# A change to a kernel

A Trainium2 kernel in Tile. Each change is traced through the code before it is run; then its result is given, and at the end why.

## The inputs

From the reference program:

~~~python
D_MODEL = 1024
BATCH = 1
SEQ = 512
DEPTH = 2
CHUNK = 64
HEAD_DIM = 64
N_MIX_HEADS = D_MODEL // HEAD_DIM
MEM_HEADS = 4
SELF_HEADS = N_MIX_HEADS - MEM_HEADS
SWA_KV_HEADS = 3
SWA_GROUP = SELF_HEADS // SWA_KV_HEADS
WINDOW = 128
WINDOW_CHUNKS = WINDOW // CHUNK
ROT_DIM = HEAD_DIM // 4
ROT_HALF = ROT_DIM // 2
ROPE_THETA = 500000.0
FOX_BLOCK = 128
MEM_LEN = 256
D_FF = ((8 * D_MODEL // 3 + 127) // 128) * 128
N_EXPERTS = 8
TOP_K = 2
EXPERT_BLOCK = 128
LN_EPS = 1e-5
NEG = -1e30
ATTN_SCALE = HEAD_DIM ** -0.5
DN_ALPHA = (2.0 * DEPTH) ** 0.25
DN_BETA = (8.0 * DEPTH) ** -0.25
N_SWA_LAYERS = (DEPTH + 1) // 2
N_FOX_LAYERS = DEPTH // 2
SWA_IN = (SELF_HEADS + 2 * SWA_KV_HEADS + MEM_HEADS) * HEAD_DIM
FOX_IN = (3 * SELF_HEADS + MEM_HEADS) * HEAD_DIM + SELF_HEADS
kernel_name = "hybrid_swa_fox_memxattn_deepnorm_moe"
_drawn_inputs = setup_inputs
def setup_inputs(seed: int = 0) -> dict:
    key = jax.random.key(seed)
    ks = jax.random.split(key, 20)
    nrm = jax.random.normal
    f32 = jnp.float32
    x = nrm(ks[0], (BATCH, SEQ, D_MODEL), f32)
    mem = nrm(ks[1], (BATCH, MEM_LEN, D_MODEL), f32)
    offset = jax.random.randint(ks[2], (BATCH, 1), 0, 1 << 16, dtype=jnp.int32)
    positions = offset + jnp.arange(SEQ, dtype=jnp.int32)[None, :]
    sd = D_MODEL ** -0.5
    sf = D_FF ** -0.5
    return {
        "x": x,
        "mem": mem,
        "positions": positions,
        "w_in_swa": nrm(ks[3], (N_SWA_LAYERS, D_MODEL, SWA_IN), f32) * sd,
        "attn_sinks": nrm(ks[4], (N_SWA_LAYERS, SELF_HEADS), f32) * 0.5,
        "w_in_fox": nrm(ks[5], (N_FOX_LAYERS, D_MODEL, FOX_IN), f32) * sd,
        "b_forget": jax.random.uniform(ks[6], (N_FOX_LAYERS, SELF_HEADS), f32, 1.0, 4.0),
        "w_mem_kv": nrm(ks[7], (DEPTH, D_MODEL, 2 * MEM_HEADS * HEAD_DIM), f32) * sd,
        "w_out": nrm(ks[8], (DEPTH, D_MODEL, D_MODEL), f32) * sd * DN_BETA,
        "ln_attn_g": 1.0 + 0.02 * nrm(ks[9], (DEPTH, D_MODEL), f32),
        "ln_attn_b": 0.02 * nrm(ks[10], (DEPTH, D_MODEL), f32),
        "w_ffn_in": nrm(ks[11], (N_SWA_LAYERS, D_MODEL, 2 * D_FF), f32) * sd,
        "w_ffn_out": nrm(ks[12], (N_SWA_LAYERS, D_FF, D_MODEL), f32) * sf * DN_BETA,
        "w_router": nrm(ks[13], (N_FOX_LAYERS, D_MODEL, N_EXPERTS), f32) * sd,
        "b_router": 0.01 * nrm(ks[14], (N_FOX_LAYERS, N_EXPERTS), f32),
        "w_exp_in": nrm(ks[15], (N_FOX_LAYERS, N_EXPERTS, D_MODEL, 2 * D_FF), f32) * sd,
        "w_exp_out": nrm(ks[16], (N_FOX_LAYERS, N_EXPERTS, D_FF, D_MODEL), f32) * sf * DN_BETA,
        "ln_ffn_g": 1.0 + 0.02 * nrm(ks[17], (DEPTH, D_MODEL), f32),
        "ln_ffn_b": 0.02 * nrm(ks[18], (DEPTH, D_MODEL), f32),
    }
def setup_inputs(seed=0):
    import zlib
    import numpy as np
    out = dict(_drawn_inputs(seed))
    spreads = {}
    factors = {'attn_sinks': 39.954, 'b_router': 3.446}
    for name, (base, spread) in spreads.items():
        noise = np.random.default_rng([zlib.crc32(name.encode()), seed]).standard_normal(out[name].shape)
        drawn = base * np.exp(spread * noise) if base else spread * noise
        out[name] = __import__('jax').numpy.asarray(drawn.astype(out[name].dtype))
    for name, factor in factors.items():
        out[name] = (out[name] * factor).astype(out[name].dtype)
    return out
~~~

## The kernel

This version passes the check below. Parts that the changes do not touch are left out, as marked.

~~~python
import math
from contextlib import ExitStack
import concourse.bass as bass
import concourse.tile as tile
from concourse import mybir
from concourse._compat import with_exitstack
FT = mybir.dt.float32
BF = mybir.dt.bfloat16
FH = mybir.dt.float16
I32 = mybir.dt.int32
AF = mybir.ActivationFunctionType
OP = mybir.AluOpType
AX = mybir.AxisListType
PSUM = bass.MemoryType.PSUM
D = 1024
S = 512
NT = S // 128
KD = D // 128
FF = 2816
KF = FF // 128
HD = 64
# ... lines 22 to 24 left out
NEXP = 8
ALPHA = 4.0 ** 0.25
# ... lines 27 to 36 left out
SW = 256.0
SX = 4.0
SM = 16.0
SA = 16.0
SQ = 8.0
SV = 8.0
SP = 4096.0
SG = 32768.0
DS = 1.0 / (SX * SW)
# ... lines 46 to 52 stand in the diff
CMAX = max(CAP)
FAR = 4096.0
NRAW = 3
PN = 2
# ... lines 57 to 63 stand in the diff
FOXC = "vv vv q k hh h h - hh h h - hh h h - h h h h h h h h - - o o o oo -"
BO = "m0mm1m23"
NHL = 7
LAG = 1
LEAD = 4
QUADS = KF // 4
KG = ((0, 8), (8, 7), (15, 7))
class Weights:
    only = 0
    def __init__(self, nc, raw, hl):
        self.nc, self.raw, self.hl = nc, raw, hl
        self.first, self.chunks = [0], []
# ... lines 76 to 78 left out
        self.deep, self.more = None, 0
# ... lines 80 to 82 left out
        self.deep, self.more = pool, n
    def add(self, *parts):
        for src, n in parts:
# ... lines 86 to 89 left out
    def load(self):
        while self.dma < len(self.chunks):
# ... lines 92 to 102 left out
            t = c[2] = pool.tile([128, CHUNK], FT, name="raw", bufs=NRAW if pool is self.raw else self.more)
            src = c[0]() if callable(c[0]) else c[0]
# ... lines 105 to 109 left out
        self.only = self.dma + n
        self.load()
        self.only = 0
    def upper(self, force):
# ... lines 114 to 120 left out
            c[3] = [self.hl.tile([128, CHUNK], FH, name=n) for n in ("wh", "wl")]
# ... lines 122 to 129 left out
        self.wait.append((t[:, p:e], h[:, p:e], l[:, p:e], e == c[1]))
# ... lines 131 to 134 left out
    def lower(self):
        src, h, l, end = self.wait.pop(0)
        self.nc.vector.scalar_tensor_tensor(l, src, SW, h, op0=OP.mult, op1=OP.subtract)
# ... lines 138 to 140 left out
    def tick(self, n=1, force=False):
        for _ in range(n):
            new = self.upper(force)
            if self.wait and (len(self.wait) > LAG or not new):
                self.lower()
# ... lines 146 to 151 left out
    def free(self, u, n=None):
        self.done = self.first[u] + n if n else self.first[u + 1]
# ... lines 154 to 165 left out
        lo, hi = c.start or 0, self.n if c.stop is None else c.stop
        return self.w.need(a)[self.which][:, o + lo:o + hi]
def split_like(t, src):
    shape = src.shape
    if len(shape) == 3:
        return t.rearrange("p (a b) -> p a b", b=shape[2])
    if len(shape) == 4:
        return t.rearrange("p (a b c) -> p a b c", b=shape[2], c=shape[3])
    return t
@with_exitstack
def trunk_kernel(ctx, tc, x, mem, positions, w_in_swa, attn_sinks, w_in_fox, b_forget, w_mem_kv, w_out,
# ... lines 177 to 179 left out
    base = ctx.enter_context(tc.tile_pool(name="base", bufs=1))
    rawp = ctx.enter_context(tc.tile_pool(name="rawp", bufs=NRAW))
    hlp = ctx.enter_context(tc.tile_pool(name="hlp", bufs=NHL))
    small = ctx.enter_context(tc.tile_pool(name="small", bufs=4))
# ... lines 184 to 186 left out
    ps = ctx.enter_context(tc.tile_pool(name="ps", bufs=1, space=PSUM))
    ctx.enter_context(tc.manual_schedule())
    def bank(name="A"):
        return ps.tile([128, 512], FT, name="bk", tag="A", bufs=4)
    def bank2():
        return ps.tile([128, 2, 512], FT, name="bk2", tag="S", bufs=2)
    def high(o, i, scale=1.0):
        nc.scalar.activation(o, i, AF.Copy, scale=scale)
    def low(o, i, scale, h):
        nc.vector.scalar_tensor_tensor(o, i, scale, h, op0=OP.mult, op1=OP.subtract)
    def mm3(o, lh, ll, rh, rl, first, last, **kw):
        nc.tensor.matmul(o, lh, rh, start=first, stop=False, **kw)
        nc.tensor.matmul(o, lh, rl, start=False, stop=False, **kw)
        nc.tensor.matmul(o, ll, rh, start=False, stop=last, **kw)
    def phase(name):
        st = ExitStack()
        return st, st.enter_context(tc.tile_pool(name=name, bufs=1, side="right", reuse_waits="tile"))
    W = Weights(nc, rawp, hlp)
# ... lines 205 to 212 left out
    def add_rows(w, k0, kn, c0, c1):
        v = wsrc(w)
        h = (kn + 1) // 2
        n = c1 - c0
        return W.add((v[:, k0:k0 + h, c0:c1], h * n), (v[:, k0 + h:k0 + kn, c0:c1], (kn - h) * n))
    def unit(u, n):
        return [View(W, u, i, n) for i in range(2)]
# ... lines 220 to 225 left out
    u_fo = [[add_rows(w_ffn_out[0], k0, kn, 512 * h, 512 * h + 512) for k0, kn in ((0, 8), (8, 8), (16, 6))]
            for h in range(2)]
# ... lines 228 to 235 left out
    def exp_src(e):
        if isinstance(e, int):
            wi, wo = w_exp_in[0, e], w_exp_out[0, e]
        else:
            wi, wo = [w[0][bass.ds(e, 1)].rearrange("o f c -> (o f) c") for w in (w_exp_in, w_exp_out)]
        return wsrc(wi), wsrc(wo)
    expert = {0: 0}
# ... lines 243 to 247 left out
    W.from_ = len(W.chunks)
# ... lines 249 to 271 left out
    xtok = base.tile([128, NT, D], FT, name="xtok")
# ... lines 273 to 281 left out
    def router_consts(pool):
        R = {}
# ... lines 284 to 293 left out
        R["first"] = base.tile([128, NEXP], FT, name="first")
        nc.vector.tensor_scalar(R["first"], R["iota8"], -1.0, None, op0=OP.mult)
# ... lines 296 to 311 left out
        R["before"] = base.tile([128, 128], BF, name="before")
        nc.vector.tensor_scalar(R["before"], jp, 0.0, None, op0=OP.is_gt)
# ... lines 314 to 324 left out
    def transposed(src, dst, t, before=lambda q: None):
# ... lines 326 to 342 left out
        for h, _, s in todo:
# ... lines 344 to 353 left out
    def ln_load(lnp, g, b, eng=nc.scalar, **kw):
        t = []
        for name, w in (("lng", g), ("lnb", b)):
            o = lnp.tile([128, D], FT, **(kw or {"name": name}))
            eng.dma_start(o, bass.AP(tensor=w.tensor, offset=w.offset, ap=[[0, 128], [1, D]]))
            t.append(o)
        return t
    def res_half(t, h, src, s, st):
        o = xtok[:, t, h * 512:(h + 1) * 512]
        nc.vector.scalar_tensor_tensor(o, o, ALPHA / s, src, op0=OP.mult, op1=OP.add)
        nc.vector.bn_stats(st[:, 6 * h:6 * h + 6], o)
# ... lines 365 to 368 left out
    def inverse(w, var, s, between=()):
        between = list(between)
        nc.scalar.activation(w[:, 1], var, AF.Sqrt, bias=eps[s][:var.shape[0]])
        nc.vector.tensor_scalar(w[:, 0], var, EPS / (s * s), None, op0=OP.add)
        for f in between[:1]:
            f()
        nc.vector.reciprocal(w[:, 1], w[:, 1])
        for f in between[1:]:
            f()
        nc.vector.tensor_mul(w[:, 2], w[:, 1], w[:, 1])
        nc.vector.scalar_tensor_tensor(w[:, 2], w[:, 2], -0.5, w[:, 0], op0=OP.mult, op1=OP.mult)
        nc.vector.scalar_tensor_tensor(w[:, 3], w[:, 2], 1.5, w[:, 1], op0=OP.add, op1=OP.mult)
# ... lines 381 to 386 left out
    def centred(o, mean, inv, gb, n):
        for h in range(2):
            centre(o, mean, gb, n, h)
            stretch(o, inv, gb, n, h)
    def shared(o, mean, inv, gb, n=128):
        off = small.tile([128, 1], FT, name="off")[:n]
        nc.vector.scalar_tensor_tensor(off, mean, -1.0, inv, op0=OP.mult, op1=OP.mult)
        for h in range(2):
            c = slice(h * 512, h * 512 + 512)
            nc.scalar.activation(o[:, c], o[:, c], AF.Identity, bias=off, scale=inv)
            nc.gpsimd.tensor_mul(o[:, c], o[:, c], gb[0][:n, c])
            nc.gpsimd.tensor_add(o[:, c], o[:, c], gb[1][:n, c])
    def norm_rows(o, st, s, gb, n, spread=False):
        mv = small.tile([128, 2], FT, name="mv")[:n]
        nc.vector.bn_aggr(mv, st)
        w = small.tile([128, 4, 1], FT, name="lnw")[:n]
        if spread:
            inverse(w, mv[:, 1:2], s)
            shared(o, mv[:, 0:1], w[:, 3], gb, n)
        else:
            inverse(w, mv[:, 1:2], s, [lambda h=h: centre(o, mv[:, 0:1], gb, n, h) for h in range(2)])
            for h in range(2):
                stretch(o, w[:, 3], gb, n, h)
    def att_scores(it):
# ... lines 411 to 425 stand in the diff
        it["w"] = w
        nc.vector.tensor_reduce(w[:, 0], sv, axis=AX.X, op=OP.max)
        if it["sink"] is not None:
            nc.vector.scalar_tensor_tensor(w[:, 1], w[:, 0], CS, it["sink"], op0=OP.mult, op1=OP.max)
            nc.vector.tensor_scalar(w[:, 1], w[:, 1], -1.0, None, op0=OP.mult)
# ... lines 431 to 433 left out
    def att_exp(it):
        nh, nk, sv, w = it["nh"], it["nk"], it["S"], it["w"]
        p = it["pool"].tile([128, 1024], FT, name="P", bufs=3)
        it["P"] = p[:, :nh * nk].rearrange("p (h n) -> p h n", h=nh)
        for h in range(nh):
            nc.scalar.activation(it["P"][:, h, :], sv[:, h, :], AF.Exp, bias=w[:, 1, h:h + 1], scale=CS,
# ... lines 440 to 455 left out
    def att_trans(it):
        nh, nkb = it["nh"], it["nk"] // 128
# ... lines 458 to 471 left out
    def att_out(it, mixT):
        nh, nkb = it["nh"], it["nk"] // 128
# ... lines 474 to 493 left out
        def step(self, it=None, fill=()):
# ... lines 495 to 551 left out
    sts = {}
    def out_half(us, mixT, gb, t, h, turn, last=None):
        s = 1.0 / (SM * SW)
        wh, wl = unit(us[h], 512)
# ... lines 556 to 589 left out
    sw, sp = phase("swa")
# ... lines 591 to 621 left out
    KH = sp.tile([128, 3, S], FH, name="KH")
    KL = sp.tile([128, 3, S], FH, name="KL")
# ... lines 624 to 650 left out
    def v_proj(t):
        wh, wl = unit(u_a, 448)
# ... lines 653 to 663 left out
    def rope_proj(u, c0, n, t):
        wh, wl = unit(u, 448 if u == u_k else 512)
# ... lines 666 to 670 left out
        nh = n // HD
# ... lines 672 to 681 left out
        r1, r2 = qk[:, :nh, 0:8], qk[:, :nh, 8:16]
        cb = cos[:, t, None, :].to_broadcast([128, nh, 8])
        sb = sin[:, t, None, :].to_broadcast([128, nh, 8])
        nc.gpsimd.tensor_mul(r[:, 0, :nh], r1, cb)
        nc.gpsimd.tensor_mul(r[:, 1, :nh], r2, sb)
        nc.gpsimd.tensor_mul(r[:, 2, :nh], r2, cb)
        nc.gpsimd.tensor_mul(r[:, 3, :nh], r1, sb)
        nc.gpsimd.tensor_sub(r1, r[:, 0, :nh], r[:, 1, :nh])
        nc.gpsimd.tensor_add(r2, r[:, 2, :nh], r[:, 3, :nh])
        return qk
    def rope_evac(g, qk, t):
        c = slice(t * 128, t * 128 + 128)
        b = bank().rearrange("p (k n) -> p k n", n=128)
        if g is None:
# ... lines 696 to 702 stand in the diff
            high(Qg[g][0:64, :, c], b[0:64])
            low(Qg[g][64:128, :, c], b[0:64], 1.0, Qg[g][0:64, :, c])
    def swa_items(g):
        for b in range(NT):
            bq = slice(b * 128, b * 128 + 128)
# ... lines 708 to 714 stand in the diff
                       v=lambda h, kb, k0=k0: [v[:, k0 + kb, g * HD:g * HD + HD] for v in V])
    att = Att(mixT, ORDS)
    late = []
    part = {"k": (u_k, 256, 192), "2": (u_k, 0, 256), "0": (u_q, 0, 256), "1": (u_q, 256, 256)}
    def swa_fill(which):
        g, t = which[0], int((which + "0")[1])
# ... lines 721 to 723 left out
        u, c0, n = part[g]
        g = None if g == "k" else int(g)
        if t == 0 and g is not None:
            Qg[g] = sp.tile([128, 4, S], FH, name="Q4", bufs=3)
        qk = rope_proj(u, c0, n, t)
# ... lines 729 to 746 left out
    for it, p in zip(swa_all(), plan, strict=True):
        att.step(it, [lambda w=w: swa_fill(w) for w in p] or [flush])
# ... lines 749 to 768 left out
    actT = (fp.tile([128, KF, S], FH, name="actTh"), fp.tile([128, KF, S], FH, name="actTl"))
# ... lines 770 to 777 left out
    for i, u in enumerate(u_fi):
        wh, wl = unit(u, 256)
        if i == 0:
            bb = [bank2(), bank2()]
# ... lines 782 to 805 left out
    R = router_consts(fp)
    selectors()
    gb = ln_load(fp, ln_ffn_g[0], ln_ffn_b[0])
    total = nc.dram_tensor("expert_sums", (S + CMAX, D), FT).ap()
    zero = fp.tile([128, D], FT, name="zero")
    nc.gpsimd.memset(zero, 0.0)
    for r in range(0, S + CMAX, 128):
        m = min(128, S + CMAX - r)
        nc.gpsimd.dma_start(total[r:r + m, :], zero[:m, :])
    s2 = 1.0 / (SA * SW)
    sts = [small.tile([128, 12], FT, name="st") for _ in range(NT)]
    for h in range(2):
        if h == 0:
            acc = [bank() for _ in range(NT)]
# ... lines 820 to 841 stand in the diff
    KM1, VM1 = mem_tiles(mp)
    fl = mp.tile([128, NT, NH], FT, name="fl")
    bf = mp.tile([128, NH], FT, name="bf")
    mixT = (mp.tile([128, KD, S], FH, name="mixTh"), mp.tile([128, KD, S], FH, name="mixTl"))
    nc.gpsimd.dma_start(bf, bass.AP(tensor=b_forget.tensor, offset=b_forget.offset, ap=[[0, 128], [1, NH]]))
    m1 = mem_kv(u_m1, memT, KM1, VM1)
    for ch in BO:
        if ch == "m":
            m1.pop(0)()
        else:
            transposed(xtok[:, int(ch), :], xT, int(ch))
    memx.close()
    fo, op = phase("fox")
    Qm = [op.tile([128, 2, S], FH, name=n, bufs=NQK) for n in ("Qx", "KHx")]
    wh, wl = unit(u_xv2, 524)
# ... lines 857 to 859 left out
        for lo, n, o in ((0, 256, 0), (512, NH, 256)):
# ... lines 861 to 871 left out
    nc.scalar.activation(fe, fe, AF.Exp, scale=-1.0)
# ... lines 873 to 887 left out
        nc.scalar.activation(cf, b, AF.Copy, scale=-1.0 / CS)
# ... lines 889 to 910 left out
    QK = {}
# ... lines 912 to 940 left out
        q, kh, kl = QK[p]
# ... lines 942 to 952 left out
    x2d = nc.dram_tensor("x2_rows", (S, D), FT).ap()
# ... lines 954 to 956 left out
    iota_c, iota8, tid, below, upto8 = [R[n] for n in ("iota_c", "iota8", "tid", "below", "upto8")]
    crow, room, full, spare, turn, first, before, ones, wr, br = [
        R[n] for n in ("crow", "room", "full", "spare", "turn", "first", "before", "ones", "wr", "br")]
    def cross(o, a, b_, op):
        return nc.vector.tensor_tensor(o, a, b_, op=op)
    def wide(v):
        return v[:, None, :].to_broadcast(V3)
# ... lines 964 to 1074 left out
    order = [(p, h, w) for p in range(4) for h in range(2) for w in (1, 0)]
    order += [(p, h, w) for h in range(2) for p in (4, 5) for w in (1, 0)]
    for it, n in zip(fox_all(), FOXC.split(), strict=True):
# ... lines 1078 to 1097 left out
    def small_t(name, shape, dt=FT):
        return me.tile(shape, dt, name=name)
    g4 = small_t("g4", V4)
    posS = small_t("posS", V3)
    XE = {}
    def blocks(s):
        return [(r, min(128, CAP[s] - r)) for r in range(0, CAP[s], 128)]
    def places(pool, col, c):
        oh = pool.tile([128, NT, CMAX], FH, name="oh", bufs=2)
        for t in range(NT):
            nc.vector.tensor_scalar(oh[:, t, :c], iota_c[:, :c], col(t), None, op0=OP.is_equal)
        return oh
    def fetch(pool, oh, n, rows_too=True):
        b = bank()
        idx = pool.tile([128, 2], I32, name="idx", bufs=2)
        to = pool.tile([128, 2], I32, name="to", bufs=2)
        rows = []
# ... lines 1115 to 1137 left out
    def add_rows(y, to, i, m):
        nc.gpsimd.indirect_dma_start(out=total, out_offset=bass.IndirectOffsetOnAxis(ap=to[:m, i:i + 1], axis=0),
                                     in_=y[:m, :], in_offset=None, compute_op=OP.add)
    def flip(rows, n, xe):
        for (r, m), g in zip(n, rows):
            for q in range(2):
                b = bank().rearrange("p (k n) -> p k n", n=128)
                for k in range(4):
                    nc.tensor.transpose(b[:, k, :m], g[:m, (4 * q + k) * 128:(4 * q + k + 1) * 128],
                                        identf[:m, :m])
                o = (slice(None), slice(4 * q, 4 * q + 4), slice(r, r + m))
                high(xe[0][o], b[:, :, :m], SX)
                low(xe[1][o], b[:, :, :m], SX, xe[0][o])
    def gate_pair(pool, C, w, xe, act, i, tick, nj=2):
        wh, wl = w
# ... lines 1153 to 1173 left out
    def down_group(C, w, act, acc, k0, kn, tick):
        wh, wl = w
        for d in range(4):
            f = slice(d * 128, d * 128 + 128)
            o = acc[d // 2][:, (d % 2) * C:(d % 2) * C + C]
            for k in range(kn):
                kk = k0 + k
                first = kk == 0 and d % 2 == 0
                lastk = kk == KF - 1
                nc.tensor.matmul(o, wh[:, k, f], act[0][:, kk, :C], start=first, stop=False, skip_group_check=True)
                nc.tensor.matmul(o, wh[:, k, f], act[1][:, kk, :C], start=False, stop=False, skip_group_check=True)
                nc.tensor.matmul(o, wl[:, k, f], act[0][:, kk, :C], start=False, stop=lastk, skip_group_check=True)
            tick()
    def block4(C, u, xe, b, tick):
        wh, wl = unit(u, 512)
        for kk in (0, 4):
            for f in range(4):
                o = b[:, f // 2, (f % 2) * C:(f % 2) * C + C]
                c = slice(f * 128, f * 128 + 128)
                for k in range(kk, kk + 4):
# ... lines 1194 to 1196 left out
                    nc.tensor.matmul(o, wl[:, k, c], xe[0][:, k, :C], start=False, stop=k == KD - 1,
                                     skip_group_check=True)
# ... lines 1199 to 1211 left out
    def down_wide(C, u, act, acc, k0, kn, tick):
        wh, wl = unit(u, D)
        for j in range(0, kn, 2):
            for d in range(KD):
                c = slice(d * 128, d * 128 + 128)
                o = acc[d // 2][:, (d % 2) * C:(d % 2) * C + C]
                for k in (j, j + 1):
                    kk = k0 + k
                    first = kk == 0 and d % 2 == 0
                    nc.tensor.matmul(o, wh[:, k, c], act[0][:, kk, :C], start=first, stop=False, skip_group_check=True)
                    nc.tensor.matmul(o, wh[:, k, c], act[1][:, kk, :C], start=False, stop=False, skip_group_check=True)
                    nc.tensor.matmul(o, wl[:, k, c], act[0][:, kk, :C], start=False, stop=kk == KF - 1,
                                     skip_group_check=True)
# ... lines 1225 to 1228 left out
    def rows_out(s, C, acc, g, to):
# ... lines 1230 to 1233 left out
        def turn_back(r, m, h, yr):
            i, c = r // 128, slice(512 * h, 512 * h + 512)
            b = bank()
            for d in range(4):
                nc.tensor.transpose(b[:m, d * 128:(d + 1) * 128], yt[:, 4 * h + d, r:r + m], identf)
            nc.scalar.activation(yr[:m, c], b[:m, :], AF.Identity, scale=g[:m, i:i + 1])
            if s == LAST - 1:
                join(X[s][i], m, c, b, g[:m, i:i + 1], st6[:m, i, 6 * h:6 * h + 6])
            if h:
                add_rows(yr, to, i, m)
        steps = [lambda: (lift(0), lift(1)), lambda: (lift(2), lift(3))]
        for r, m in blocks(s):
            yr = mx.tile([128, D], FT, name="yr", bufs=2)
            steps += [lambda r=r, m=m, h=h, yr=yr: turn_back(r, m, h, yr) for h in range(2)]
        return steps
# ... lines 1249 to 1265 stand in the diff
            nc.scalar.activation(yt[:, 2 * q:2 * q + 2, :C],
                                 acc[q][:, :2 * C].rearrange("p (d c) -> p d c", c=C), AF.Copy, scale=1.0 / (SA * SW))
        def later():
            for r, m in n:
                b = bank()
                for d in range(4):
                    nc.tensor.transpose(b[:m, d * 128:(d + 1) * 128], yt[:, d, r:r + m], identf)
                put(r, m, b)
        return later
    V2 = [128, NEXP, NEXP]
    a2, b2, c2 = small_t("a2", V2), small_t("b2", V2), small_t("c2", V2)
    cnt, key, slot, cntS, nits, cum8 = [small_t(n, [128, NEXP]) for n in ("cnt", "key", "slot", "cntS", "nits", "cum8")]
    ose = small_t("ose", V2)
    more = small_t("more", [128, NEXP, NT])
    toti = small_t("toti", [128, 1], I32)
    def look(o, m, v, tmp):
        cross(tmp, m, v[:, None, :].to_broadcast(V2), OP.mult)
        nc.vector.tensor_reduce(o, tmp, axis=AX.X, op=OP.add)
    top = small_t("top", [128, NEXP])
    over = small_t("over", [128, NEXP, NT])
# ... lines 1286 to 1291 left out
    def order_of():
        nc.vector.tensor_copy(cnt, pb[:, 64:64 + NEXP])
        cross(a2, key[:, None, :].to_broadcast(V2), key[:, :, None].to_broadcast(V2), OP.is_gt)
        nc.vector.tensor_reduce(slot, a2, axis=AX.X, op=OP.add)
        cross(ose, slot[:, None, :].to_broadcast(V2), turn[:, :, None].to_broadcast(V2), OP.is_equal)
        look(cntS, ose, cnt, b2)
        cross(more, cntS[:, :, None].to_broadcast([128, NEXP, NT]), room, OP.is_gt)
# ... lines 1299 to 1305 left out
    eidf = small_t("eidf", [128, NEXP])
# ... lines 1307 to 1311 left out
    gateE = small_t("gateE", V3)
# ... lines 1313 to 1316 left out
        nc.vector.tensor_reduce(o, t3, axis=AX.X, op=OP.add)
    def lists():
        look(eidf, ose, iota8, a2)
        nc.vector.tensor_copy(eid, eidf)
        cross(g4, ose[:, None, :, :].to_broadcast(V4), posm[:, :, None, :].to_broadcast(V4), OP.mult)
        nc.vector.tensor_reduce(posS, g4, axis=AX.X, op=OP.add)
    def gates():
        for i in range(2):
            nc.vector.tensor_scalar(sel[i], rank, float(i), None, op0=OP.is_equal)
            chosen(pr[:, i], i, lg)
        nc.vector.tensor_sub(gt[:, 0], pr[:, 1], pr[:, 0])
        nc.scalar.activation(gt[:, 0], gt[:, 0], AF.Exp)
        nc.vector.tensor_scalar(gt[:, 1], gt[:, 0], 1.0, None, op0=OP.add)
        nc.vector.reciprocal(gt[:, 1], gt[:, 1])
        nc.vector.tensor_mul(gt[:, 2], gt[:, 0], gt[:, 1])
        cross(gateE, sel[0], deep(gt[:, 1]), OP.mult)
        cross(t3, sel[1], deep(gt[:, 2]), OP.mult)
        cross(gateE, gateE, t3, OP.add)
    def gate_parts():
        cross(g4, ose[:, None, :, :].to_broadcast(V4), gateE[:, :, None, :].to_broadcast(V4), OP.mult)
        nc.vector.tensor_reduce(gateS, g4, axis=AX.X, op=OP.add)
        nc.vector.tensor_scalar(gateS, gateS, SG, None, op0=OP.mult)
        for i in range(3):
# ... lines 1340 to 1425 stand in the diff
    def small_work():
        lists()
        yield
        gates()
        yield
        gate_parts()
        yield
        for t in range(NT):
            nc.scalar.activation(xtok[:, t, :], xtok[:, t, :], AF.Copy, scale=ALPHA)
            yield
    def ready(s, rows):
        XE[s] = [mx.tile([128, KD, CMAX], FH, name=f"xe{i}") for i in range(2)] if s % 2 else XA
        flip(rows, blocks(s), XE[s])
    W.piece = PIECE
    gbx = ln_load(mx, ln_ffn_g[1], ln_ffn_b[1])
    chores = small_work()
    next(chores)
    pend = []
    def late_work():
        while pend:
            pend.pop(0)()
    def tick():
        if pend:
            pend.pop(0)()
        next(chores, None)
# ... lines 1451 to 1457 stand in the diff
            i = r // 128
            o = b[:m, 8 + 3 * i:11 + 3 * i]
            for t in range(NT):
                nc.tensor.matmul(o, oh[:, t, r:r + m], parts[:, t, s, :], start=t == 0, stop=t == NT - 1)
        for r, m in blocks(s):
            i = r // 128
            o = b[:m, 8 + 3 * i:11 + 3 * i]
            nc.vector.tensor_reduce(g[:m, i:i + 1], o, axis=AX.X, op=OP.add)
        return g
    def residual(s, rows):
        X[s] = [me.tile([128, D], FT, name="x6"), rows[1]] if len(rows) > 1 else [rows[0]]
        for (r, m), x, o in zip(blocks(s), X[s], rows):
            nc.scalar.activation(x[:m, :], o[:m, :], AF.Copy, scale=ALPHA)
    def sums_of(s, idx):
        for i, (r, m) in enumerate(blocks(s)):
            nc.gpsimd.indirect_dma_start(out=X[s][i][:m, :], out_offset=None, in_=total,
                                         in_offset=bass.IndirectOffsetOnAxis(ap=idx[:m, i:i + 1], axis=0),
                                         compute_op=OP.add)
    def rows_done(s, i, st, to):
        m = blocks(s)[i][1]
        norm_rows(X[s][i][:m, :], st[:m, :], 1.0, gbx, m)
        nc.gpsimd.indirect_dma_start(out=out[0], out_offset=bass.IndirectOffsetOnAxis(ap=to[:m, i:i + 1], axis=0),
                                     in_=X[s][i][:m, :], in_offset=None, bounds_check=S - 1, oob_is_err=False)
    def token_sums(t):
        nc.gpsimd.dma_start(xtok[:, t, :], total[t * 128:(t + 1) * 128, :], accum_op=OP.add)
    mvs = small_t("mvs", [128, NT, 2])
    lnw = small_t("lnw4", [128, 4, NT])
    def stats(t):
        st = small.tile([128, 12], FT, name="st")
# ... lines 1487 to 1494 stand in the diff
        jobs.setdefault((s, i), []).append(f)
    L6 = LAST - 1
    at(L6 - 1, 9, lambda: residual(L6, rows))
    at(L6, 5, lambda: sums_of(L6, at_[L6][0]))
# ... lines 1499 to 1509 stand in the diff
    at(LAST, 4, lambda: sums_of(LAST, at_[LAST][0]))
    at_, G = {}, {}
    for s in range(NEXP):
        C = CAP[s]
        act = [mx.tile([128, KF, CMAX], FH, name=f"act{i}", bufs=1) for i in range(2)]
        for i, u in enumerate(u_ei[s]):
            if i < 2 * QUADS:
                if i % 2 == 0:
                    sa = mx.tile([128, 4, CMAX], FT, name="sa", bufs=2)
                b = bank2()
                block4(C, u, XE[s], b, tick)
                rest = quad(C, b, i % 2, sa, act, i // 2)
            else:
                rest = gate_pair(mx, C, unit(u, 256), XE[s], act, 2 * QUADS, tick)
            W.free(u)
            pend.extend(rest)
            if (s, i) == (0, 2):
                for _ in range(2):
                    next(chores, None)
                G[0] = own_gates(0, oh, bank())
            if (s, i) == (0, 0):
                oh = places(me, lambda t: posm[:, t, 0:1], CAP[0])
            if (s, i) == (0, 1):
                _, _, *at_[0] = fetch(me, oh, blocks(0), False)
            if s + 1 < NEXP:
                if i == 2:
                    oh = places(me, lambda t: posS[:, t, s + 1:s + 2], CAP[s + 1])
# ... lines 1537 to 1540 left out
                if i == 8:
                    ready(s + 1, rows)
            for f in jobs.get((s, i), ()):
                f()
        if s < LAST:
            acc = [bank() for _ in range(4)]
            for gi, u in enumerate(u_eo[s]):
                kn = min(4, KF - 4 * gi)
                down_wide(C, u, act, acc, 4 * gi, kn, tick)
                W.free(u)
                for f in jobs.get((s, 11 + gi), ()):
                    f()
            pend.extend(rows_out(s, C, acc, G[s], at_[s][1]))
        else:
# ... lines 1555 to 1571 stand in the diff
_INS = ['x', 'mem', 'positions', 'w_in_swa', 'attn_sinks', 'w_in_fox', 'b_forget', 'w_mem_kv', 'w_out',
        'ln_attn_g', 'ln_attn_b', 'w_ffn_in', 'w_ffn_out', 'w_router', 'b_router', 'w_exp_in', 'w_exp_out',
        'ln_ffn_g', 'ln_ffn_b']
def kernel(**inputs):
    import numpy as np
    import concourse.bacc as bacc
# ... lines 1578 to 1580 left out
    for name in _INS:
        a = np.ascontiguousarray(inputs[name])
        arrays[f"in_{name}_dram"] = a
        args.append(nc.dram_tensor(f"in_{name}_dram", a.shape, mybir.dt.from_np(a.dtype), kind="ExternalInput").ap())
    args.append(nc.dram_tensor("out_0_dram", (1, S, D), FT, kind="ExternalOutput").ap())
# ... lines 1586 to 1589 left out
~~~

## The check

Each version is built for the chip and then run in the instruction-level simulator with its race detector on. The run must end, and the outputs must be finite and agree with the reference within bounds. A version can fail by a data race, a semaphore race, a deadlock, NaN or inf, wrong values, a read of memory that it has not written, or a refusal by the build. The simulator fills memory that was never written with NaN and refuses most reads of bytes that still belong to an earlier tile. Tile gives a tile its slot at its first write; tiles of one tag take their slots in the order in which the code first writes them, while other ready work may be reordered; a deadlock over slots is found when the kernel is built.

## Change 1, to the kernel above

~~~diff
--- before.py
+++ after.py
@@ -46,7 +46,7 @@
 CS = HD ** -0.5 / (SQ * SQ)
 CHUNK = 2096
 PIECE = 1048
-CAP = [160, 128, 152, 134, 144, 140, 168, 124]
+CAP = [160, 128, 152, 134, 144, 140, 168, 128]
 TURN = [0, 6, 2, 5, 3, 4, 1, 7]
 NDEEP = 4
 LAST = NEXP - 1
@@ -57,7 +57,6 @@
 KEEP = 1
 PRE = 4
 LDV = 2
-SHF = 4
 NQK = 3
 ORDS, ORDX = "WFSOTMLN", "wFSTMNLO"
 SWAF = "k0+20 k1+21 k2+22 k3+23 00 10 01 11 02 12 - 03 13 - o o o o o"
@@ -411,15 +410,22 @@
         nh, nk = it["nh"], it["nk"]
         b2 = bank2()
         it["S"] = b2.rearrange("p a n -> p (a n)").rearrange("p (h n) -> p h n", h=nh)[:, :, :nk]
+        bank_of = lambda i: i * 2 // nh
         for i in range(nh):
             h = it["order"][i]
             o = it["S"][:, i, :]
-            add = it["add"](h)
-            nc.tensor.matmul(o, it["q"](h), it["kh"](h), start=True, stop=False)
-            for lo, n, a, bb in add:
-                nc.tensor.matmul(o[:, lo:lo + n], a, bb, start=False, stop=False, skip_group_check=n < nk)
-            a = it["rows"](h)
-            nc.tensor.matmul(o, it["q"](h)[a], it["kl"](h)[a], start=False, stop=True)
+            first = i == 0 or bank_of(i) != bank_of(i - 1)
+            nc.tensor.matmul(o, it["q"](h), it["kh"](h), start=first, stop=False, skip_group_check=True)
+            for lo, n, a, bb in it["add"](h):
+                nc.tensor.matmul(o[:, lo:lo + n], a, bb, start=False, stop=False, skip_group_check=True)
+            if it["rows"] is None:
+                nc.tensor.matmul(o, it["q"](h), it["kl"](h), start=False, stop=True, skip_group_check=True)
+        if it["rows"] is not None:
+            for i in sorted(range(nh), key=lambda i: i % (nh // 2)):
+                h = it["order"][i]
+                a = it["rows"](h)
+                nc.tensor.matmul(it["S"][:, i, :], it["q"](h)[a], it["kl"](h)[a], start=False, stop=True,
+                                 skip_group_check=True)
     def att_max(it):
         nh, sv = it["nh"], it["S"]
         w = small.tile([128, 6, nh], FT, name="attw", tag=f"attw{nh}")
@@ -696,7 +702,7 @@
             for k in range(3):
                 nc.tensor.transpose(b[:, k, :], qk[:, 2 * k:2 * k + 2, :].rearrange("p i d -> p (i d)"), identf)
             high(KH[:, :, c], b[:, :3, :])
-            low(KL[0:64, :, c], b[0:64, :3, :], 1.0, KH[0:64, :, c])
+            low(KL[:, :, c], b[:, :3, :], 1.0, KH[:, :, c])
         else:
             for k in range(4):
                 nc.tensor.transpose(b[:64, k, :], qk[:, k, :], identf)
@@ -708,7 +714,7 @@
             k0 = max(b - 1, 0)
             nk = 128 * (b + 1 - k0)
             kc = slice(k0 * 128, k0 * 128 + nk)
-            yield dict(nh=4, nk=nk, order=range(4), rows=lambda h: slice(0, 64), pool=sp, b=b, blk=2 * g,
+            yield dict(nh=4, nk=nk, order=range(4), rows=None, pool=sp, b=b, blk=2 * g,
                        sink=sinks[:, 4 * g:4 * g + 4], add=lambda h, nk=nk: [(0, nk, identb, smask[:, 256 - nk:])],
                        q=lambda h, bq=bq: Qg[g][:, h, bq],
                        kh=lambda h, kc=kc: KH[:, g, kc], kl=lambda h, kc=kc: KL[:, g, kc],
@@ -820,22 +826,27 @@
         else:
             b4 = [bank2() for _ in range(NT // 2)]
             acc = [b4[t % 2][:, t // 2, :] for t in range(NT)]
-        k0 = 0
-        for gi, u in enumerate(u_fo[h]):
-            kn = (8, 8, 6)[gi]
-            wh, wl = unit(u, 512)
+        def down(t, gi):
+            k0, kn = 8 * gi, (8, 8, 6)[gi]
+            wh, wl = unit(u_fo[h][gi], 512)
+            c = slice(t * 128, t * 128 + 128)
+            for k in range(kn):
+                mm3(acc[t], actT[0][:, k0 + k, c], actT[1][:, k0 + k, c], wh[:, k, :], wl[:, k, :],
+                    k0 + k == 0, k0 + k == KF - 1)
+            W.tick(1)
+        for gi in range(1 if h else 3):
             for t in range(NT):
-                c = slice(t * 128, t * 128 + 128)
-                for k in range(kn):
-                    mm3(acc[t], actT[0][:, k0 + k, c], actT[1][:, k0 + k, c], wh[:, k, :], wl[:, k, :],
-                        k0 + k == 0, k0 + k == KF - 1)
-                if k0 + kn == KF:
+                down(t, gi)
+                if gi == 2:
                     res_half(t, h, acc[t], s2, sts[t])
-                    if h == 1:
-                        norm_rows(xtok[:, t, :], sts[t], s2, gb, 128, t < SHF)
-                W.tick(1)
-            W.free(u)
-            k0 += kn
+            W.free(u_fo[h][gi])
+        if h:
+            for t in range(NT):
+                down(t, 1)
+                down(t, 2)
+                res_half(t, h, acc[t], s2, sts[t])
+                norm_rows(xtok[:, t, :], sts[t], s2, gb, 128)
+            W.free(u_fo[h][2])
     fx.close()
     mix1, mp = phase("mix1")
     Vx = (mp.tile([128, NT, NH * HD], FH, name="Vxh"), mp.tile([128, NT, NH * HD], FH, name="Vxl"))
@@ -1249,17 +1260,20 @@
     def join(x, m, c, b, g, st):
         nc.vector.scalar_tensor_tensor(x[:m, c], b[:m, :], g, x[:m, c], op0=OP.mult, op1=OP.add)
         nc.vector.bn_stats(st, x[:m, c])
-    def down_direct(C, w, act, acc, k0, kn, tick):
+    def down_direct(C, w, act, acc, k0, kn, tick, cols=((0, 512),), between=None):
         wh, wl = w
-        o = acc[0][:C, :]
-        for k in range(kn):
-            kk = k0 + k
-            a, b = act[0][:, kk, :C], act[1][:, kk, :C]
-            nc.tensor.matmul(o, a, wh[:, k, :], start=kk == 0, stop=False)
-            nc.tensor.matmul(o, a, wl[:, k, :], start=False, stop=False)
-            nc.tensor.matmul(o, b, wh[:, k, :], start=False, stop=kk == KF - 1)
-            if k % 2:
-                tick()
+        for c0, c1 in cols:
+            o, c = (acc[0][:C, c0:c1] if len(acc) == 1 else acc[c0 // 256][:C, :256]), slice(c0, c1)
+            for k in range(kn):
+                kk = k0 + k
+                a, b = act[0][:, kk, :C], act[1][:, kk, :C]
+                nc.tensor.matmul(o, a, wh[:, k, c], start=kk == 0, stop=False, skip_group_check=True)
+                nc.tensor.matmul(o, a, wl[:, k, c], start=False, stop=False, skip_group_check=True)
+                nc.tensor.matmul(o, b, wh[:, k, c], start=False, stop=kk == KF - 1, skip_group_check=True)
+                if k % 2:
+                    tick()
+            if between:
+                between(c0, c1)
     def down_rows(pool, C, n, acc, put):
         yt = pool.tile([128, 4, CMAX], FT, name="yt")
         for q in range(2):
@@ -1340,86 +1354,6 @@
             nc.vector.tensor_copy(parts[:, :, :, i], gateS)
             if i < 2:
                 cross(gateS, gateS, parts[:, :, :, i], OP.subtract)
-    nit = nc.values_load(toti[0:1, 0:1], min_val=0, max_val=NEXP * NT,
-                         skip_runtime_bounds_check_because="a count of blocks, at most four for each expert")
-    itc = small_t("itc", [128, 1])
-    nc.gpsimd.memset(itc, 0.0)
-    lx, lp = phase("over")
-    with tc.If(nit > 0, preferred_fallthrough_block=False):
-        with tc.For_i(0, nit) as _:
-            order_of()
-            lists()
-            gates()
-            z = lp.tile([128, 8, NEXP], FT, name="z")
-            nc.vector.tensor_reduce(nits, more, axis=AX.X, op=OP.add)
-            look(cum8, upto8, nits, c2)
-            nc.vector.tensor_scalar(z[:, 0], cum8, itc, None, op0=OP.is_le)
-            nc.vector.tensor_reduce(z[:, 1, 0:1], z[:, 0], axis=AX.X, op=OP.add)
-            nc.vector.tensor_scalar(z[:, 2], iota8, z[:, 1, 0:1], None, op0=OP.is_equal)
-            nc.vector.tensor_sub(z[:, 3], cum8, nits)
-            cross(z[:, 3], z[:, 3], z[:, 2], OP.mult)
-            nc.vector.tensor_reduce(z[:, 1, 1:2], z[:, 3], axis=AX.X, op=OP.add)
-            nc.vector.tensor_sub(z[:, 1, 1:2], itc, z[:, 1, 1:2])
-            cross(z[:, 4], crow, z[:, 2], OP.mult)
-            nc.vector.tensor_reduce(z[:, 1, 2:3], z[:, 4], axis=AX.X, op=OP.add)
-            nc.vector.scalar_tensor_tensor(z[:, 1, 2:3], z[:, 1, 1:2], 128.0, z[:, 1, 2:3], op0=OP.mult, op1=OP.add)
-            cross(z[:, 5], eidf, z[:, 2], OP.mult)
-            nc.vector.tensor_reduce(z[:, 1, 3:4], z[:, 5], axis=AX.X, op=OP.add)
-            ei = lp.tile([128, 2], I32, name="ei")
-            nc.vector.tensor_copy(ei[:, 0:1], z[:, 1, 3:4])
-            nc.vector.tensor_scalar(z[:, 6], iota8, z[:, 1, 3:4], None, op0=OP.is_equal)
-            nc.vector.tensor_scalar(itc, itc, 1.0, None, op0=OP.add)
-            pc = lp.tile([128, NT, NEXP], FT, name="pc")
-            pq = lp.tile([128, NT], FT, name="pq")
-            cross(pc, posS, wide(z[:, 2]), OP.mult)
-            nc.vector.tensor_reduce(pq, pc, axis=AX.X, op=OP.add)
-            nc.vector.tensor_scalar(pq, pq, z[:, 1, 2:3], None, op0=OP.subtract)
-            gq = lp.tile([128, NT], FT, name="gq")
-            cross(pc, gateE, wide(z[:, 6]), OP.mult)
-            nc.vector.tensor_reduce(gq, pc, axis=AX.X, op=OP.add)
-            er = nc.sync.value_load(ei[0:1, 0:1], min_val=0, max_val=NEXP - 1)
-            n = [(0, 128)]
-            xe = [lp.tile([128, KD, 128], FH, name=f"xe{i}") for i in range(2)]
-            act = [lp.tile([128, KF, 128], FH, name=f"act{i}") for i in range(2)]
-            oh = places(lp, lambda t: pq[:, t:t + 1], 128)
-            rows, b, _, to = fetch(lp, oh, n)
-            flip(rows, n, xe)
-            ohf = lp.tile([128, NT, 128], FT, name="yrow")
-            nc.vector.tensor_copy(ohf, oh[:, :, :128])
-            for t in range(NT):
-                nc.tensor.matmul(b[:, 8:9], ohf[:, t, :], gq[:, t:t + 1], start=t == 0, stop=t == NT - 1)
-            gr = lp.tile([128, 1], FT, name="gr")
-            nc.vector.tensor_copy(gr, b[:, 8:9])
-            def here(srcs):
-                h, l = lp.tile([128, 2048], FH, name="h"), lp.tile([128, 2048], FH, name="l")
-                r = lp.tile([128, 2048], FT, name="r")
-                off = 0
-                for src in srcs:
-                    m = off + src.shape[1] * src.shape[2]
-                    nc.sync.dma_start(split_like(r[:, off:m], src), src)
-                    off = m
-                high(h[:, :off], r[:, :off], SW)
-                low(l[:, :off], r[:, :off], SW, h[:, :off])
-                return h, l
-            wi, wo = exp_src(er)
-            for j in range(KF):
-                w = here([wi[:, :, 128 * j:128 * j + 128], wi[:, :, FF + 128 * j:FF + 128 * j + 128]])
-                for f in gate_pair(lp, 128, [v[:, :2048].rearrange("p (s k c) -> p s k c", s=2, c=128) for v in w], xe, act,
-                                   j, lambda: None, 1):
-                    f()
-            yrow = lp.tile([128, D], FT, name="xg0")
-            for h in range(2):
-                acc = [bank(), bank()]
-                for k0 in range(0, KF, 4):
-                    kn = min(4, KF - k0)
-                    w = here([wo[:, k0:k0 + kn, 512 * h:512 * h + 512]])
-                    down_group(128, [v[:, :kn * 512].rearrange("p (k c) -> p k c", c=512) for v in w], act, acc, k0, kn,
-                               lambda: None)
-                def put(r, m, b, h=h):
-                    nc.scalar.activation(yrow[:, 512 * h:512 * h + 512], b, AF.Identity, scale=gr)
-                down_rows(lp, 128, n, acc, put)()
-            add_rows(yrow, to, 0, 128)
-    lx.close()
     W.load()
     order_of()
     mxx, mx = phase("slots")
@@ -1451,7 +1385,7 @@
         W.tick(1 if W.hcut >= W.done + LEAD else 2)
     X = {}
     st6 = small_t("st6", [128, 2, 12])
-    st7 = small_t("st7", [128, 12])
+    st7 = small_t("st7", [128, 24])
     def own_gates(s, oh, b):
         g = me.tile([128, 2], FT, name="gown", bufs=2)
         for r, m in blocks(s):
@@ -1487,8 +1421,8 @@
         for h in range(2):
             nc.vector.bn_stats(st[:, 6 * h:6 * h + 6], xtok[:, t, 512 * h:512 * h + 512])
         nc.vector.bn_aggr(mvs[:, t, :], st)
-    def norm_out(t):
-        centred(xtok[:, t, :], mvs[:, t, 0:1], lnw[:, 3, t:t + 1], gbx, 128)
+    def norm_out(t, gb):
+        centred(xtok[:, t, :], mvs[:, t, 0:1], lnw[:, 3, t:t + 1], gb, 128)
         nc.scalar.dma_start(out[0, t * 128:(t + 1) * 128, :], xtok[:, t, :])
     jobs = {}
     def at(s, i, f):
@@ -1499,11 +1433,11 @@
     for t in range(NT):
         at(L6, 5, lambda t=t: token_sums(t))
         at(L6, 7 if t < 2 else 8, lambda t=t: stats(t))
-        at(L6, 10 + t, lambda t=t: norm_out(t))
+        at(L6, 10 + t, lambda t=t: norm_out(t, gbx))
     at(L6, 9, lambda: inverse(lnw, mvs[:, :, 1], 1.0))
     at(L6, 9, lambda: residual(LAST, rows))
     for i in range(len(blocks(L6))):
-        at(LAST, 14 + i, lambda i=i: rows_done(L6, i, st6[:, i, :], at_[L6][1]))
+        at(LAST, 11 + i, lambda i=i: rows_done(L6, i, st6[:, i, :], at_[L6][1]))
     g7 = small_t("g7", [128, 1])
     at(LAST, 2, lambda: nc.vector.tensor_scalar(g7[:CAP[LAST]], G[LAST][:CAP[LAST], 0:1],
                                               1.0 / (SA * SW * SG), None, op0=OP.mult))
@@ -1555,17 +1489,116 @@
             for gi, u in enumerate(u_eo[s]):
                 h, (k0, kn) = gi // 3, KG[gi % 3]
                 if k0 == 0:
-                    acc = [bank()]
-                down_direct(C, unit(u, 512), act, acc, k0, kn, tick)
+                    acc = [bank() for _ in range(1 + h)]
+                    first_half = first_half if h else acc[0]
+                last = k0 + kn == KF
+                def rest(c0, c1, acc=acc, h=h):
+                    for q in range(c0, c1, 256):
+                        c, i = slice(512 * h + q, 512 * h + q + 256), 2 * h + q // 256
+                        v = acc[1][:, :256] if h and q else acc[0][:, q:q + 256]
+                        pend.append(lambda c=c, i=i, v=v: join(X[s][0], C, c, v, g7[:C, :], st7[:C, 6 * i:6 * i + 6]))
+                    if h:
+                        late_work()
+                down_direct(C, unit(u, 512), act, acc, k0, kn, tick, ((0, 256), (256, 512)) if h else ((0, 512),),
+                            rest if last else None)
                 W.free(u)
                 for f in jobs.get((s, 11 + gi), ()):
                     f()
-                if k0 + kn == KF:
-                    c = slice(512 * h, 512 * h + 512)
-                    pend.append(lambda b=acc[0], c=c, h=h: join(X[s][0], C, c, b, g7[:C, :], st7[:C, 6 * h:6 * h + 6]))
     late_work()
     rows_done(LAST, 0, st7, at_[LAST][1])
     mxx.close()
+    nit = nc.values_load(toti[0:1, 0:1], min_val=0, max_val=NEXP * NT,
+                         skip_runtime_bounds_check_because="a count of blocks, at most four for each expert")
+    lx, lp = phase("over")
+    with tc.If(nit > 0, preferred_fallthrough_block=False):
+        C = CAP[LAST]
+        itc = lp.tile([128, 1], FT, name="itc")
+        nc.gpsimd.memset(itc, 0.0)
+        yl = lp.tile([128, D], FT, name="yl")
+        for q in range(4):
+            v = first_half[:, 256 * q:256 * q + 256] if q < 2 else acc[q - 2][:, :256]
+            nc.scalar.activation(yl[:C, 256 * q:256 * q + 256], v[:C], AF.Identity, scale=g7[:C])
+        add_rows(yl, at_[LAST][1], 0, C)
+        with tc.For_i(0, nit) as _:
+            z = lp.tile([128, 8, NEXP], FT, name="z")
+            nc.vector.tensor_reduce(nits, more, axis=AX.X, op=OP.add)
+            look(cum8, upto8, nits, c2)
+            nc.vector.tensor_scalar(z[:, 0], cum8, itc, None, op0=OP.is_le)
+            nc.vector.tensor_reduce(z[:, 1, 0:1], z[:, 0], axis=AX.X, op=OP.add)
+            nc.vector.tensor_scalar(z[:, 2], iota8, z[:, 1, 0:1], None, op0=OP.is_equal)
+            nc.vector.tensor_sub(z[:, 3], cum8, nits)
+            cross(z[:, 3], z[:, 3], z[:, 2], OP.mult)
+            nc.vector.tensor_reduce(z[:, 1, 1:2], z[:, 3], axis=AX.X, op=OP.add)
+            nc.vector.tensor_sub(z[:, 1, 1:2], itc, z[:, 1, 1:2])
+            cross(z[:, 4], crow, z[:, 2], OP.mult)
+            nc.vector.tensor_reduce(z[:, 1, 2:3], z[:, 4], axis=AX.X, op=OP.add)
+            nc.vector.scalar_tensor_tensor(z[:, 1, 2:3], z[:, 1, 1:2], 128.0, z[:, 1, 2:3], op0=OP.mult, op1=OP.add)
+            cross(z[:, 5], eidf, z[:, 2], OP.mult)
+            nc.vector.tensor_reduce(z[:, 1, 3:4], z[:, 5], axis=AX.X, op=OP.add)
+            ei = lp.tile([128, 2], I32, name="ei")
+            nc.vector.tensor_copy(ei[:, 0:1], z[:, 1, 3:4])
+            nc.vector.tensor_scalar(z[:, 6], iota8, z[:, 1, 3:4], None, op0=OP.is_equal)
+            nc.vector.tensor_scalar(itc, itc, 1.0, None, op0=OP.add)
+            pc = lp.tile([128, NT, NEXP], FT, name="pc")
+            pq = lp.tile([128, NT], FT, name="pq")
+            cross(pc, posS, wide(z[:, 2]), OP.mult)
+            nc.vector.tensor_reduce(pq, pc, axis=AX.X, op=OP.add)
+            nc.vector.tensor_scalar(pq, pq, z[:, 1, 2:3], None, op0=OP.subtract)
+            gq = lp.tile([128, NT], FT, name="gq")
+            cross(pc, gateE, wide(z[:, 6]), OP.mult)
+            nc.vector.tensor_reduce(gq, pc, axis=AX.X, op=OP.add)
+            er = nc.sync.value_load(ei[0:1, 0:1], min_val=0, max_val=NEXP - 1)
+            n = [(0, 128)]
+            xe = [lp.tile([128, KD, 128], FH, name=f"xe{i}") for i in range(2)]
+            act = [lp.tile([128, KF, 128], FH, name=f"act{i}") for i in range(2)]
+            oh = places(lp, lambda t: pq[:, t:t + 1], 128)
+            rows, b, _, to = fetch(lp, oh, n)
+            flip(rows, n, xe)
+            ohf = lp.tile([128, NT, 128], FT, name="yrow")
+            nc.vector.tensor_copy(ohf, oh[:, :, :128])
+            for t in range(NT):
+                nc.tensor.matmul(b[:, 8:9], ohf[:, t, :], gq[:, t:t + 1], start=t == 0, stop=t == NT - 1)
+            gr = lp.tile([128, 1], FT, name="gr")
+            nc.vector.tensor_copy(gr, b[:, 8:9])
+            def here(srcs):
+                h, l = [hlp.tile([128, CHUNK], FH, name=v) for v in ("wh", "wl")]
+                r = rawp.tile([128, CHUNK], FT, name="raw", bufs=NRAW)
+                off = 0
+                for src in srcs:
+                    m = off + src.shape[1] * src.shape[2]
+                    nc.sync.dma_start(split_like(r[:, off:m], src), src)
+                    off = m
+                high(h[:, :off], r[:, :off], SW)
+                low(l[:, :off], r[:, :off], SW, h[:, :off])
+                return h, l
+            wi, wo = exp_src(er)
+            for j in range(KF):
+                w = here([wi[:, :, 128 * j:128 * j + 128], wi[:, :, FF + 128 * j:FF + 128 * j + 128]])
+                for f in gate_pair(lp, 128, [v[:, :2048].rearrange("p (s k c) -> p s k c", s=2, c=128) for v in w], xe, act,
+                                   j, lambda: None, 1):
+                    f()
+            yrow = lp.tile([128, D], FT, name="xg0")
+            for h in range(2):
+                part = [bank(), bank()]
+                for k0 in range(0, KF, 4):
+                    kn = min(4, KF - k0)
+                    w = here([wo[:, k0:k0 + kn, 512 * h:512 * h + 512]])
+                    down_group(128, [v[:, :kn * 512].rearrange("p (k c) -> p k c", c=512) for v in w], act, part, k0, kn,
+                               lambda: None)
+                def put(r, m, b, h=h):
+                    nc.scalar.activation(yrow[:, 512 * h:512 * h + 512], b, AF.Identity, scale=gr)
+                down_rows(lp, 128, n, part, put)()
+            add_rows(yrow, to, 0, 128)
+        gbx = ln_load(lp, ln_ffn_g[1], ln_ffn_b[1])
+        for t in range(NT):
+            nc.scalar.dma_start(xtok[:, t, :], x2d[t * 128:(t + 1) * 128, :])
+            nc.scalar.activation(xtok[:, t, :], xtok[:, t, :], AF.Copy, scale=ALPHA)
+            token_sums(t)
+            stats(t)
+        inverse(lnw, mvs[:, :, 1], 1.0)
+        for t in range(NT):
+            norm_out(t, gbx)
+    lx.close()
     mex.close()
     deepx.close()
     zx.close()
~~~

### Trace

1. The hunks in order.
 - `CAP[7]` goes 124 to 128; `CMAX` stays 168.
 - `SHF` is removed.
 - `att_scores`: start flags go per bank in tag "S". The `kl` matmuls either span all rows or move to the end.
 - `rope_evac`: `KL` is written on 128 partitions.
 - `swa_items`: `rows=None`.
 - First FFN down projection: for `h == 1`, groups 1 and 2 run per token tile. `norm_rows` loses its spread argument.
 - `down_direct` gains `cols` and `between`.
 - The overflow block is removed ahead of the expert loop.
 - `st7` becomes [128, 24]; `norm_out` takes `gb`; `rows_done(L6)` moves to jobs 11 and 12.
 - The last down projection uses one bank, then two.
 - The overflow block is put at the end. It borrows "wh", "wl" and "raw" slots and recomputes all outputs.

2. `CAP[7] = 128`: does another block or a longer tile appear? `blocks(7)` gives `[(0, 128)]`, one block as with 124. `oh` and `act` are CMAX wide, and `g7[:CAP[LAST]]` writes 128 partitions. `residual(LAST, rows)` still takes the one-row list. The lines that build `room` and `crow` are left out.

3. `att_scores` with nh=4: the view stride is 1024/4 = 256 floats, so heads 0 and 1 lie in one bank and 2 and 3 in the other. `bank_of` gives 0, 0, 1, 1, so `first` is True at i=0 and i=2. Does head 1 with start=False add to old data? Per the Trainium skill's PSUM page, the first flag clears the bits of the whole 2 KiB bank on the written quadrants, and a clear bit makes the next matmul overwrite. Head 0 sets bits on its own columns only, so head 1's first matmul overwrites. Its mask matmul and `kl` matmul then accumulate. With nk=128 only columns 0-127 of each stride are written and read. For nh=2 the strides are full banks and both heads get first=True.

4. The delayed `kl` matmuls have K=64 where `rows(h)` is a half. The skill's PSUM page warns that writes of different row tiles may not meet in one bank. For nh=4 the sort by `i % 2` gives 0, 2, 1, 3, which is banks 0, 1, 0, 1; for nh=2 it gives banks 0, 1. Could positions 0 and 1 overlap across position 2? Position 2 uses one of the two 64-row halves. If it shares position 0's half, it streams after it, and position 1 starts after 2. If it takes the other half, position 1 either repeats position 0's half and queues behind it. Matmuls start in order, so neighbours in time are in different banks. The full-height matmuls around the sequence occupy every row. The accumulate flags hold, because no start=True occurs in a head's bank between its `kh` and its `kl`.

5. SWA with rows=None reads `KL[:, g, kc]` on 128 partitions. Who writes 64-127? `low(KL[:, :, c], b[:, :3, :], 1.0, KH[:, :, c])` does. Its inputs are three full 128x128 transposes and the `high` just before it. `Q4` holds high rows in 0-63 and low rows in 64-127, and the existing full-height `kh` product needs K repeated in both halves. The new term is thus Q-low times K-low, a small correct addition. One PSUM input and one SBUF input on VectorE are legal.

6. FFN down, h=1: group 0 runs for t=0..3 and is freed. Then t=0 runs groups 1 and 2, and so on. Flags: k0+k == 0 occurs only in group 0 and KF-1 = 21 only in group 2 (16+5). Each acc[t] is its own bank: b4[0][0], b4[1][0], b4[0][1], b4[1][1]. Can weight slots deadlock, since both groups stay held? Rows split as (4,4) and (3,3) of 512 columns, 2048 and 1536 elements per part, each within CHUNK 2096. That makes 4 chunks against NHL=7. `W.free(u_fo[h][2])` advances `done` past both. `res_half(0)` reads one bank while PE writes another.

7. `norm_rows(..., 128)` takes the centre/stretch path already in the code. `SHF` has no other printed use.

8. `down_direct`, h=0: one bank, columns 0-511. For h=1, columns 0-255 go to acc[0][:, :256] and 256-511 to acc[1][:, :256]. Units run (0,8), (8,7), (15,7), each unit making both passes. start fires at kk=0 once in each bank, and weights are sliced by `c`, so the values match. Does a join meet a PE write? After the last unit's first pass, `late_work` joins acc[0] while PE writes acc[1]; a different bank answers it.

9. `rest` for h=0 makes views 0-255 and 256-511 of acc[0] with i=0, 1; for h=1 it makes i=2, 3. That fills 4×6 = 24 columns of `st7`, all before `rows_done(LAST, 0, st7, ...)`. Each group has 256 elements, so aggregation is even. Defaults bind `acc`, `h`, `c`, `i` and `v`; `C` is constant here. The name `rest` was a list, consumed by `pend.extend(rest)` before redefinition.

10. `rows_done(L6, i)` at 11 and 12: are the L6 joins done? `rows_out` queues 2 + 2·2 = 6 steps, and ticks during eleven input units pop them; `st6` is complete. It still precedes LAST's write to `out`.

11. Bank slots of tag "A", 4 buffers: `first_half` takes one and h=1 takes two, with no fourth taken before the end. In `tc.If` all three are read by ScalarE before the loop asks for banks. `first_half` keeps its slot through that last access, and the loop's `part` avoids rebinding `acc`.

12. Overflow inputs: `more` comes from `order_of()` before the expert loop. `eidf` and `posS` come from `lists()`, and `gateE` from `gates()`, through `chores`; all are persistent `small_t` tiles. Printed later code does not rewrite them. `toti` was read before that call in the old code too, so its writer lies earlier in lines left out. `itc` is zeroed inside the If before the loop.

13. `here` takes [128, 2096] tiles and fills at most 2048, reading only `:off`. The slots belong to finished weight chunks, and dependencies cover the release. Each trip ends at the full back-edge barrier. Space: lp drops h, l, r (4+4+8 KiB) and adds yl and two norm rows (4+4+4 KiB), with `mx` closed.

14. Is `total` complete? Experts 0-6 reach it through `add_rows` when h is 1; expert 7 through `yl` on all 128 rows and four 256-column quarters scaled by `g7`. The loop adds the rest. Then `xtok` is reloaded from `x2d`, scaled by ALPHA, accumulated from `total`, normalised and written. The reload follows the earlier `out` DMA's read of `xtok`; Tile orders those DRAM and SBUF accesses. `gbx` is rebound only after `rows_done(LAST)` and the queued lambdas have run.

15. The riskiest new access is the If block's late read of `first_half` together with rewriting `out`. It is closed by the slot count of 3 against 4 and by tracked dependencies. The row-tile order of step 4 also holds. What stays uncertain is in lines left out. The forecast is a pass.

Verdict before the run: it passes the check (chance of passing: 79 in 100).

### Result

The version deadlocked.

~~~text
DeadlockException: Deadlock detected!
Tile bk_24647 (needed by I-24589, BassTileLoopBlock from kernel.py::1522) is waiting for a slot of tag 'A' of pool 'ps' (bufs=4); only 3 of that tag's slots are held (by bk_24253, bk_24394, bk_24395), but this control-flow block can't start until as many are free as its body uses.
If the tiles on a line above must be live at the same time, raise bufs= for their tag or give some of them another tag.
  line 1619, in kernel: with tile.TileContext(nc) as tc:
~~~

## Trying a fix

The message says that the loop block at line 1522 needs slots of tag 'A' for its body, while bk_24253, bk_24394 and bk_24395 hold three of the four. By count these are `first_half` and the two banks of `acc`. Change 1 reads them in the copy to `yl` inside `tc.If`. A tile from outside that is read inside is likely held until the whole If block ends, and the `tc.For_i` stands inside that block, so one slot stays free. The body asks for `b` in `fetch`, the banks of `flip`, `part[0]`, `part[1]` and the bank of `down_rows`. Step 11 counted the reads as enough to free the slots. A repair can end the banks' last use before the If. Copying `yl` there suffices; more `bufs` would cost PSUM banks.

~~~diff
--- before.py
+++ after.py
@@ -1511,12 +1511,12 @@
                          skip_runtime_bounds_check_because="a count of blocks, at most four for each expert")
     lx, lp = phase("over")
+    C = CAP[LAST]
+    yl = lp.tile([128, D], FT, name="yl")
+    for q in range(4):
+        v = first_half[:, 256 * q:256 * q + 256] if q < 2 else acc[q - 2][:, :256]
+        nc.scalar.activation(yl[:C, 256 * q:256 * q + 256], v[:C], AF.Identity, scale=g7[:C])
     with tc.If(nit > 0, preferred_fallthrough_block=False):
-        C = CAP[LAST]
         itc = lp.tile([128, 1], FT, name="itc")
         nc.gpsimd.memset(itc, 0.0)
-        yl = lp.tile([128, D], FT, name="yl")
-        for q in range(4):
-            v = first_half[:, 256 * q:256 * q + 256] if q < 2 else acc[q - 2][:, :256]
-            nc.scalar.activation(yl[:C, 256 * q:256 * q + 256], v[:C], AF.Identity, scale=g7[:C])
         add_rows(yl, at_[LAST][1], 0, C)
         with tc.For_i(0, nit) as _:
~~~

The four copies now stand before the If, so all three banks can be released there and the loop finds four free slots of tag 'A'. `yl` stays in `lp`, so the space total is the same, and only the scatter of `yl` remains conditional. The copy now also runs without overflow, which changes no output. The remaining risk is a fault that the deadlock hid, such as a held slot of "wh", "wl" or "raw", or a left-out line about `to`. Chance of passing: 80 in 100.

The patched version passed the check.

The run confirms the placement: with the four copies ahead of `tc.If`, the build ends and the check passes, though the patched version was not run on a chip. It cures the fault for the check. It gives up the condition on the copy to `yl`, which now also runs when `nit` is 0. The two builds show that the three slots are still held at the nested loop when the reads stand in the If, and no longer block it when the reads stand before the If. They do not show at which point after that Tile would release a tile read inside the If.

## Why change 1 failed

The deciding rule is the message's own: this control-flow block, the loop at line 1522, can't start until as many slots of tag 'A' are free as its body uses. That the reads of `first_half` and `acc` are written ahead of the loop does not help while they stand in the If around it.

Before the change the overflow block stood ahead of the expert loop, where these three banks had not yet been taken.

On a chip. The build stops while the instructions are being ordered, so no program exists and nothing reaches a chip.

The trace in hindsight. Step 11 went wrong: "In `tc.If` all three are read by ScalarE before the loop asks for banks." It took a written last read for a freed slot, although the read is inside a control-flow block and the tiles were made outside. It also counted 3 against 4 and never counted what the loop body needs. `part = [bank(), bank()]` already needs 2 against 1 free, and that line is printed.

Step 15 repeated the error with "the slot count of 3 against 4", though it did pick the right access as the riskiest.

Step 4 leaves its case analysis unfinished: "position 1 either repeats position 0's half and queues behind it" names one alternative and omits the other, in which position 1 takes position 2's half and queues behind position 2. No fault was shown there, and the patched version keeps those lines. Steps 9 and 10 hold in their counts, 24 columns of `st7` and 6 steps of `rows_out`.

To carry over. When a change makes an If or loop block read tiles allocated outside it, count those slots as held while a loop nested inside starts, and compare the remainder of that tag with what the loop's body takes.
